# A change to a kernel

A Trainium2 kernel in Tile. Each change is traced through the code before it is run; then its result is given, and at the end why.

## The inputs

From the reference program:

~~~python
D_MODEL = 2048
BATCH = 1
SEQ = 512
DEPTH = 2
SSM_WIDTH = D_MODEL // 2
SSM_GROUP = 16
SSM_GROUPS = SSM_WIDTH // SSM_GROUP
SSM_STATE = 64
ATTN_WIDTH = D_MODEL - SSM_WIDTH
HEAD_DIM = 64
ATTN_HEADS = ATTN_WIDTH // (2 * HEAD_DIM)
MIX_WIDTH = SSM_WIDTH + ATTN_WIDTH
IN_WIDTH = 2 * SSM_WIDTH + 4 * ATTN_WIDTH
ROPE_THETA = 10000.0
Q_BLOCK = 128
NORM_EPS = 1e-6
DT_MIN = 1e-3
DT_MAX = 1e-1
kernel_name = "hybrid_s5_diffattn_adaln_trunk"
~~~

The reference program's inputs, by name, type and shape:

~~~text
x: float32 [1, 512, 2048]
c: float32 [1, 2048]
positions: int32 [1, 512]
norm_g: float32 [2, 2048]
w_ada: float32 [2, 2048, 6144]
b_ada: float32 [2, 6144]
w_in: float32 [2, 2048, 6144]
w_out: float32 [2, 2048, 2048]
ssm_a_re: float32 [2, 64, 64]
ssm_a_im: float32 [2, 64, 64]
ssm_b_re: float32 [2, 64, 64, 16]
ssm_b_im: float32 [2, 64, 64, 16]
ssm_c_re: float32 [2, 64, 16, 64]
ssm_c_im: float32 [2, 64, 16, 64]
ssm_d: float32 [2, 64, 16]
ssm_log_step: float32 [2, 64]
w_glu: float32 [2, 1024, 2048]
b_glu: float32 [2, 2048]
lam_q1: float32 [2, 64]
lam_k1: float32 [2, 64]
lam_q2: float32 [2, 64]
lam_k2: float32 [2, 64]
sub_g: float32 [2, 128]
final_g: float32 [2048]
~~~

## The kernel

This version passes the check below. Parts that the changes do not touch are left out, as marked.

~~~python
import math
from contextlib import ExitStack
import numpy as np
import concourse.bass as bass
import concourse.tile as tile
from concourse import mybir
from concourse._compat import with_exitstack
F32 = mybir.dt.float32
F32R = mybir.dt.float32r
BF16 = mybir.dt.bfloat16
I32 = mybir.dt.int32
AF = mybir.ActivationFunctionType
ALU = mybir.AluOpType
AX = mybir.AxisListType
DEPTH = 2
D = 2048
S = 512
P = 128
KT = D // P
NG = 64
EPS = 1e-6
NEG = -1.0e30
MAGIC = 12582912.0
PP_NG = 0
PP_BA = PP_NG + DEPTH * 16
PP_BG = PP_BA + DEPTH * 32
PP_SG = PP_BG + DEPTH * 16
PP_C = PP_SG + DEPTH
PP_ARE = PP_C + 16
PP_AIM = PP_ARE + DEPTH * NG
PP_W = PP_AIM + DEPTH * NG
CS_ID = 0
CS_MASK = CS_ID + P
CS_INVF = CS_MASK + P
CS_SG1 = CS_INVF + 1
CS_SG2 = CS_SG1 + 1
CS_SGR = CS_SG2 + 1
CS_TAP = CS_SGR + 1
CS_W = CS_TAP + P
UL = 32 + 16 + 48 + 16 + 32
NR = 2
NH = 4
SHARED = 8192
SIDE = 2560
WARM = 80
def idle(n):
    for _ in range(3 * n):
        yield
class Prog:
    def __init__(self, ctx, tc, io):
# ... lines 51 to 53 left out
        sp = ctx.enter_context(tc.tile_pool(name="sb", bufs=1))
        pp = ctx.enter_context(tc.tile_pool(name="ps", bufs=1, space=bass.MemoryType.PSUM))
        dp = ctx.enter_context(tc.tile_pool(name="dr", bufs=1, space=bass.MemoryType.DRAM))
        self.sp = sp
        self.hth = sp.tile([P, KT, S], F32R, name="hth")
        self.htl = sp.tile([P, KT, S], F32R, name="htl")
        self.hi = [sp.tile([P, 1024], F32R, name=f"hi{i}") for i in range(NH)]
        self.lo = [sp.tile([P, 1024], F32R, name=f"lo{i}") for i in range(NH)]
        self.TOT = 52992 - 2 * KT * S - 2 * NH * 1024 - SHARED - SIDE
        self.sb = sp.tile([P, self.TOT], F32, name="sb")
        self.top = 0
        self.bank = [pp.tile([P, 512], F32, name=f"bk{i}") for i in range(8)]
        self.sc = self.bank[5:7]
        self.uD = [dp.tile([1024, 512], F32, name=f"uD{i}") for i in range(DEPTH)]
        self.yD = [dp.tile([NG, P, 64], F32, name=f"yD{i}") for i in range(DEPTH)]
        self.kD = [dp.tile([112 + NG * 2048], F32, name=f"kD{i}") for i in range(DEPTH)]
        self.vD = [dp.tile([S, 1024], F32, name=f"vD{i}") for i in range(DEPTH)]
        self.yaD = [dp.tile([8, P, 512], F32, name=f"yaD{i}") for i in range(DEPTH)]
        self.xD = dp.tile([S, D], F32, name="xD")
        self.zD = [dp.tile([8, P, 512], F32, name=f"zD{i}") for i in range(DEPTH)]
        self.csD = dp.tile([2, 32, 512], F32, name="csD")
# ... lines 75 to 77 left out
        self.steps = 0
        self.raw = [self.alloc(1024) for _ in range(NR)]
        self.raw_at, self.raw_used = {}, {}
        self.n_dma = self.n_split = self.n_done = 0
        self.n_units = DEPTH * UL
    def alloc(self, n):
        a = self.top
        self.top += n
        assert self.top <= self.TOT, (self.top, self.TOT)
        return a
    def v(self, off, n):
        return self.sb[:, off:off + n]
    def shared(self, n, dt, name):
        return self.sp.tile([P, n], dt, name=name, tag="shared")
    def side(self, dt, name):
        self.sd = self.sp.tile([P, SIDE], dt, name=name, tag="side")
    def v2(self, off, n):
        return self.sd[:, off:off + n]
    def act(self, out, in_, func, **kw):
        self.nc.scalar.activation(out=out, in_=in_, func=func, **kw)
    def tt(self, out, a, b, op):
        self.nc.vector.tensor_tensor(out=out, in0=a, in1=b, op=op)
    def ts(self, out, a, s1, op0, s2=None, op1=None):
        if op1 is None:
            self.nc.vector.tensor_scalar(out=out, in0=a, scalar1=s1, scalar2=None, op0=op0)
        else:
            self.nc.vector.tensor_scalar(out=out, in0=a, scalar1=s1, scalar2=s2, op0=op0, op1=op1)
    def stt(self, out, a, s, b, op0, op1):
        self.nc.vector.scalar_tensor_tensor(out=out, in0=a, scalar=s, in1=b, op0=op0, op1=op1)
    def dma(self, out, in_):
        self.nc.gpsimd.dma_start(out=out, in_=in_)
    def mm(self, out, l, r, a, z):
        return self.nc.tensor.matmul(out, lhsT=l, rhs=r, start=a, stop=z)
    def mm3(self, ps, lh, ll, rh, rl, first, last):
        self.mm(ps, lh, rh, first, False)
        self.mm(ps, lh, rl, False, False)
        self.mm(ps, ll, rh, False, last)
    def tr(self, out, in_):
        return self.nc.tensor.transpose(out, in_, self.ident)
    def exp_acc(self, out, x, t, w):
        k, r, p = t
        M = ALU.mult
        A = ALU.add
# ... lines 121 to 137 left out
    def sincos(self, co, si, x, t):
        n, z, s, c, q = t
        M = ALU.mult
        A = ALU.add
# ... lines 142 to 171 left out
    def rsqrt(self, y, x, t):
        for _ in self.rsqrt_ops(y, x, t):
            pass
    def rsqrt_ops(self, y, x, t):
        M = ALU.mult
# ... lines 177 to 190 left out
    def cmul(self, orr, oi, ar, ai, br, bi, t):
        M = ALU.mult
        self.tt(orr, ar, br, M)
        self.tt(t, ai, bi, M)
        self.tt(orr, orr, t, ALU.subtract)
        yield from idle(1)
        self.tt(oi, ar, bi, M)
        self.tt(t, ai, br, M)
        self.tt(oi, oi, t, ALU.add)
    def step(self, pe=None, evac=None, units=1, first=False):
        self.steps += 1
        if first:
            self._evacs()
        due = [f for n, f in self.deferred if n <= self.steps]
# ... lines 205 to 217 left out
    def _evacs(self):
        evacs, self.evacs = self.evacs, []
        for f in evacs:
            f()
    def spawn(self, prio, g, early=False):
        if not early:
            next(g)
        self.bg.append((prio, g))
        self.bg.sort(key=lambda e: e[0])
    def busy(self, g):
        return any(e[1] is g for e in self.bg)
    def _phase(self):
        for e in list(self.bg):
            try:
                next(e[1])
            except StopIteration:
                self.bg.remove(e)
    def later(self, n, f):
        self.deferred.append((self.steps + n, f))
    def drain(self, g):
        while self.busy(g):
            self.step(units=0)
    def raw_of(self, u):
        return self.raw_at.get(u, self.raw[u % NR])
    def stream_ahead(self, most=99):
        nc = self.nc
        while True:
            moved = False
            u = self.n_dma
            if u < self.n_units and self.raw_used.get(self.raw_of(u), -1) < self.n_split:
                self.raw_used[self.raw_of(u)] = u
                nc.sync.dma_start(out=self.v(self.raw_of(u), 1024), in_=self.io["w"][u])
                self.n_dma += 1
                moved = True
            if most and self.n_split < self.n_dma and self.n_split < self.n_done + NH:
                most -= 1
                u = self.n_split
                raw = self.v(self.raw_of(u), 1024)
                h = self.hi[u % NH]
                self.act(h, raw, AF.Copy)
                self.tt(self.lo[u % NH], raw, h.bitcast(F32), ALU.subtract)
                self.n_split += 1
                moved = True
            if not moved:
                return
    def unit(self, u):
        assert self.n_done <= u < self.n_split, (self.n_done, u, self.n_split)
        return self.hi[u % NH], self.lo[u % NH]
class Names:
    pass
def build(ctx, tc, io):
    q = Prog(ctx, tc, io)
    nc = q.nc
    M, A, SUB = ALU.mult, ALU.add, ALU.subtract
    v = q.v
    bank = q.bank
    hth, htl = q.hth, q.htl
    cst = q.alloc(CS_W)
    par = q.alloc(PP_W)
    q.ident = v(cst + CS_ID, P)
    idm = v(q.alloc(128), 128).bitcast(BF16)
    idb, maskb = idm[:, 0:P], idm[:, P:]
    ones = v(q.alloc(P), P)
    cos_o, sin_o = q.alloc(512), q.alloc(512)
    COS, SIN = v(cos_o, 512), v(sin_o, 512)
    cs_o = q.alloc(16)
    mod_o = [(q.alloc(16), q.alloc(16)) for _ in range(DEPTH)]
    lam_o = q.alloc(DEPTH)
    sgl_o = q.alloc(DEPTH)
    bgh_o = q.alloc(DEPTH * 8)
    small_o = q.alloc(64)
    aRaw = [q.alloc(1024) for _ in range(2)]
    aAcc = q.alloc(512)
    R5 = q.alloc(4416)
    RA = q.top
    RAN = q.TOT - q.top
    v2 = q.v2
    def pc(col, n=1):
        return v(par + col, n)
    def cc(col, n=1):
        return v(cst + col, n)
    def layout(base, limit, **sizes):
        r = Names()
        o = base
        for name, (count, n) in sizes.items():
            got = []
            for _ in range(count):
                got.append(o)
                o += n
            setattr(r, name, got if count > 1 else got[0])
        assert o <= base + limit, (o - base, limit)
        return r
    ra = layout(RA, RAN, x=(2, 512), za=(2, 512), v=(1, 512), p0=(1, 768), p1=(1, 1024),
                wt0=(1, 384), wt1=(1, 512), of=(1, 512), sw=(1, 512), sm=(2, 32))
    ra.p, ra.wt = [ra.p0, ra.p1], [ra.wt0, ra.wt1]
    qa_o, kb_o, kl_o = [0, 512], [1024, 1536], 2048
    s5 = layout(R5, 4416, U=(2, 512), BE=(2, 384), K=(2, 128), D=(2, 128), PR=(1, 512),
                PI=(1, 512), GR=(1, 512), GI=(1, 512), A8=(1, 64))
    s5.g1, s5.g2 = s5.GR, s5.GI
    s5.run = (((v2, 0, 0, 7), (v2, 2048, 7, 1)), ((v, ra.of, 0, 7), (v2, 2192, 7, 1)))
    s5.A, s5.T = ra.p[0], ra.wt[0] - 128
    s5.tab = [RA + 2048 + 64 * i for i in range(24)]
    s5.tw = RA + 3584
    sh = layout(0, SHARED, X=(1, NG * 65), A=(1, 1024), B=(2, 1024))
    gl = layout(R5, 4416, gate=(1, D), g=(2, 512), zs=(2, 512))
    yst_o = [RA + 2048 + 512 * i for i in range(8)]
    no = layout(RA, RAN, xn=(3, D), ssq=(4, 8), t=(4, 4))
    no.hf, no.ot = [0, 512], [1024, 1536]
    ut_o = no.ot
    fg_o = no.xn[2]
    vst_o = [no.xn[0] + 512 * i for i in range(4)]
    ada_o = [RA, RA + 1024]
    nc.sync.dma_start(out=v(cst, CS_W), in_=io["cst"])
    nc.sync.dma_start(out=v(par, PP_W), in_=io["par"])
    xt = [q.shared(4 * D, F32, "x0")]
    q.side(F32, "sd0")
    def xv(st, c0=0, n=D):
        return xt[0][:, st * D + c0:st * D + c0 + n]
    x_in = io["x"]
    for st in range(4):
        nc.sync.dma_start(out=xv(st), in_=x_in[st * P:(st + 1) * P, :])
    nc.vector.memset(ones, 1.0)
    nc.vector.tensor_copy(out=idb, in_=cc(CS_ID, P))
    nc.vector.tensor_copy(out=maskb, in_=cc(CS_MASK, P))
    t16 = v(small_o, 16)
    q.act(t16, pc(PP_C, 16), AF.Tanh, scale=0.5)
    q.stt(v(cs_o, 16), t16, 1.0, pc(PP_C, 16), A, M)
    q.ts(v(cs_o, 16), v(cs_o, 16), 0.5, M)
    def setup_gen():
        yield from idle(6)
        tw = [v(RA + 128 * i, 128) for i in range(10)]
        posi = v(RA + 1280, 128).bitcast(I32)
        for b in range(4):
            q.dma(posi[b * 32:(b + 1) * 32, :], io["positions"][0, b * 128:(b + 1) * 128].partition_broadcast(32))
        lv = v(RA + 1408, DEPTH * 256)
        q.dma(lv, io["lam"].partition_broadcast(P))
        yield from idle(2)
        nc.vector.tensor_copy(out=tw[0], in_=posi)
        q.ts(tw[0], tw[0], cc(CS_INVF), M)
        yield from idle(1)
        yield from q.sincos(tw[6], tw[7], tw[0], tw[1:6])
        yield from idle(1)
        for b in range(4):
            for i, w in enumerate((tw[6], tw[7])):
                q.dma(q.csD[i, :, b * 128:(b + 1) * 128], w[b * 32:(b + 1) * 32, :])
        yield from idle(2)
        for b in range(4):
            for i, w in enumerate((COS, SIN)):
                q.dma(w[b * 32:(b + 1) * 32, :], q.csD[i])
        lv4 = lv.rearrange("p (l f d) -> p l f d", l=DEPTH, f=4)
        lp = v(RA + 128, DEPTH * 128)
        lp4 = lp.rearrange("p (l f d) -> p l f d", l=DEPTH, f=2)
        q.tt(lp4, lv4[:, :, 0:2, :], lv4[:, :, 2:4, :], M)
        ls = v(small_o + 16, 2 * DEPTH)
        nc.vector.tensor_reduce(out=ls, in_=lp.rearrange("p (a d) -> p a d", d=64), axis=AX.X, op=A)
        le = v(small_o + 20, 2 * DEPTH)
        yield from q.exp_acc(le, ls, [v(small_o + 24 + 4 * i, 4) for i in range(3)], 4)
        for l in range(DEPTH):
            li = 0.8 - 0.6 * math.exp(-0.3 * l)
            q.tt(v(lam_o + l, 1), v(small_o + 20 + 2 * l, 1), v(small_o + 21 + 2 * l, 1), SUB)
            q.ts(v(lam_o + l, 1), v(lam_o + l, 1), li, A, -1.0, M)
            q.ts(v(sgl_o + l, 1), pc(PP_SG + l), 0.5 * (1.0 - li), M)
            q.ts(v(bgh_o + 8 * l, 8), pc(PP_BG + 16 * l + 8, 8), 0.5, M)
        zz = v(RA + 1024, 112)
        nc.vector.memset(zz[0:1, :], 0.0)
        for l in range(DEPTH):
            q.dma(q.kD[l][0:112].unsqueeze(0), zz[0:1, :])
        yield from idle(2)
        q.ts(SIN, SIN, cc(CS_SGR), M)
    def ada_acc(raw, h, acc=None, first=False):
        for k in range(2):
            kk = 2 * h + k
            t = raw[:, 512 * k:512 * k + 512]
            a = v(aAcc, 512) if acc is None else acc[k]
            if kk == 0 or first:
                q.ts(a, t, v(cs_o + kk, 1), M)
            else:
                q.stt(a, t, v(cs_o + kk, 1), a, M, A)
    def ada_sum(c):
        b = bank[4]
        if c < 8:
            for k in range(4):
                q.mm(b[:, k:k + 1], v(aAcc + P * k, P), ones[:, 0:1], True, True)
        else:
            q.mm(b, ones, v(aAcc, 512), True, True)
    def ada_out(l, c):
        b = bank[4]
        if c < 8:
            k0 = 4 * (c % 4)
            f_o, s_o = mod_o[l]
            bb = pc(PP_BA + 32 * l + 16 * (c // 4) + k0, 4)
            if c < 4:
                q.tt(v(s_o + k0, 4), b[:, 0:4], bb, A)
            else:
                q.tt(v(f_o + k0, 4), b[:, 0:4], bb, A)
                q.stt(v(f_o + k0, 4), v(f_o + k0, 4), 1.0, pc(PP_NG + 16 * l + k0, 4), A, M)
        else:
            g0 = gl.gate + (c - 8) * 512
            q.tt(v(g0, 512), b, v(g0, 512), A)
    def ada_gen(l, chunks, ring, per, gate=False, late=0):
        units = [(c, h) for c in chunks for h in range(8)]
        def load(i):
            if i < len(units):
                c, h = units[i]
                nc.sync.dma_start(out=v(ring[i % len(ring)], 1024), in_=io["wada"][l, c, h])
        if gate:
            q.dma(v(gl.gate, D), io["bgate"][l].partition_broadcast(P))
        for i in range(len(ring)):
            load(i)
        yield
        yield
        yield
        def acc(i, n):
            for k in range(i, i + n):
                ada_acc(v(ring[k % len(ring)], 1024), units[k][1])
                load(k + len(ring))
        i = 0
        while i < len(units):
            c, h = units[i]
            n = per if isinstance(per, int) else per[i // 8]
# ... lines 438 to 447 left out
            if h + n == 8:
                if i == len(units):
                    yield from idle(late)
                yield
# ... lines 452 to 458 left out
    def norm_ops(st, ncol):
        y, xx, t = (v(no.t[i] + st, 1) for i in range(3))
        nc.vector.tensor_reduce(out=xx, in_=v(no.ssq[st], ncol), axis=AX.X, op=A)
        yield
        q.ts(xx, xx, 1.0 / D, M, EPS, A)
        yield
        yield from q.rsqrt_ops(y, xx, t)
    def norm_stats(st, ncol):
        for _ in norm_ops(st, ncol):
            pass
        return v(no.t[0] + st, 1)
    woven = [iter(())]
    def hb_norm(st):
        q.act(v(no.xn[st % 3], D), xv(st), AF.Copy, scale=v(no.t[0] + st, 1))
    TB = (7, 0, 1, 4)
    def hb_trans(xn, tb):
        for kb in range(4):
            for k in range(4):
                q.tr(bank[tb[kb]][:, k * P:(k + 1) * P], xn[:, (4 * kb + k) * P:(4 * kb + k + 1) * P])
    def hb_scale(l, kbs=range(4)):
        f_o, s_o = mod_o[l]
        for kb in kbs:
            for k in range(4):
                kk = 4 * kb + k
                t, x = v2(512 * kb + k * P, P), bank[TB[kb]][:, k * P:(k + 1) * P]
                if kb % 2 == 0:
                    q.act(t, x, AF.Identity, scale=v(f_o + kk, 1), bias=v(s_o + kk, 1))
                else:
                    q.ts(t, x, v(f_o + kk, 1), M, v(s_o + kk, 1), A)
                    next(woven[0], 0)
    def hb_split(st, kbs=(0, 2, 1, 3)):
        for kb in kbs:
            dh = hth[:, 4 * kb:4 * kb + 4, st * P:(st + 1) * P]
            dl = htl[:, 4 * kb:4 * kb + 4, st * P:(st + 1) * P]
            hf3 = v2(512 * kb, 512).rearrange("p (k s) -> p k s", k=4)
            q.act(dh, hf3, AF.Copy)
            q.tt(dl, hf3, dh.bitcast(F32), SUB)
            next(woven[0], 0)
    S5 = [Names() for _ in range(DEPTH)]
    for o in S5:
        o.d = o.u = o.r = o.v = 0
        o.done = o.read = False
    def s5_load_be(l, j, lo):
        q.dma(v(s5.BE[j % 2], 384), io["be"][l, j, :, lo:lo + 384])
    def s5_load_u(l, j):
        src = q.uD[l][j * P:(j + 1) * P, :].rearrange("(g q) (s c) -> (q s) g c", q=16, c=64)
        q.dma(v(s5.U[j % 2], 512).rearrange("p (g c) -> p g c", c=64), src)
    def tab3(o):
        return v(o, 512).rearrange("p (g t) -> p g t", t=8)
    def s5_prep(l):
        T = [v(x, 64) for x in s5.tab]
        are, aim = pc(PP_ARE + NG * l, NG), pc(PP_AIM + NG * l, NG)
        lst, step, xr, th, er, co, si = T[0:7]
        q.dma(lst, io["lstep"][l].partition_broadcast(P))
# ... lines 513 to 521 left out
        PR, PI, GR, GI, TW = (tab3(x) for x in (s5.PR, s5.PI, s5.GR, s5.GI, s5.tw))
# ... lines 523 to 528 left out
        q.tt(den, den, t0, A)
        nc.vector.reciprocal(out=den, in_=den)
        yield from idle(1)
        q.tt(fr, nr, are, M)
# ... lines 533 to 539 left out
        yield from idle(1)
        nc.vector.tensor_copy(out=PR[:, :, 0], in_=a1r)
        nc.vector.tensor_copy(out=PI[:, :, 0], in_=a1i)
        for n in (1, 2, 4):
            ar = PR[:, :, n - 1].unsqueeze(2).to_broadcast([P, NG, n])
            ai = PI[:, :, n - 1].unsqueeze(2).to_broadcast([P, NG, n])
            yield from q.cmul(PR[:, :, n:2 * n], PI[:, :, n:2 * n], ar, ai, PR[:, :, 0:n], PI[:, :, 0:n], TW[:, :, 0:n])
            yield from idle(1)
        nc.vector.tensor_copy(out=GR[:, :, 0], in_=fr)
        nc.vector.tensor_copy(out=GI[:, :, 0], in_=fi)
        frb = fr.unsqueeze(2).to_broadcast([P, NG, 7])
        fib = fi.unsqueeze(2).to_broadcast([P, NG, 7])
# ... lines 552 to 555 left out
    def s5_gen(l):
        o = S5[l]
        GR, GI = tab3(s5.GR), tab3(s5.GI)
        s5_load_be(l, 0, 0)
        q.dma(v(s5.D[0], 128), io["ssm_d"][l, 0:P].partition_broadcast(P))
        yield from idle(1)
        nc.vector.memset(o.X[:, :, 0], 0.0)
        yield from idle(1)
        IC = [[None] * 8 for _ in range(2)]
        for i in range(2):
            for f, a, g0, n in s5.run[i]:
                t = f(a, 144 * n).rearrange("p (g e) -> p g e", e=144)
                q.act(t[:, :, 0:P], q.ident.unsqueeze(1).to_broadcast([P, n, P]), AF.Copy)
                for g in range(n):
                    IC[i][g0 + g] = t[:, g]
        yield from idle(1)
        def place(g):
            return (q.sc + [bank[4]])[g // 3], (P if g >= 6 else 0) + (g % 3) * 144
        def wide(b):
            n = 3 if b < 2 else 2
            o0 = P if b == 2 else 0
            return (q.sc + [bank[4]])[b][:, o0:o0 + 144 * n].rearrange("p (g e) -> p g e", e=144)
        def built(j):
            kk = v(s5.K[j % 2], 128)
# ... lines 580 to 588 left out
            for b in range(3):
                w3 = wide(b)
                g0, n = 3 * b, w3.shape[1]
                q.act(o.B[j % 2][:, P * g0:P * (g0 + n)].rearrange("p (g e) -> p g e", e=P), w3[:, :, 0:P], AF.Copy)
            o.r = j + 1
        for j in range(8):
# ... lines 595 to 599 left out
            R = o.A[j % 2]
# ... lines 601 to 619 left out
            for g in range(8):
                b, c0 = place(g)
                q.mm(b[:, c0:c0 + 144], R[:, g * P:(g + 1) * P], IC[j % 2][g], True, True)
            yield
        while o.v < 6:
# ... lines 625 to 629 left out
    def s5_state_gen(l):
        o = S5[l]
        todo = got = 0
        while o.v < 8:
            yield
            if todo > o.v:
                j = o.v
                q.act(o.X[:, 8 * j:8 * j + 8, 1:65], bank[3].rearrange("p (g c) -> p g c", c=64), AF.Copy)
                o.v = j + 1
            if got < 8 and o.d > got and o.v >= got - 1:
                s5_load_u(l, got)
                got += 1
                def there(n=got):
                    o.u = n
# ... lines 644 to 646 left out
            if j < 8 and o.u > j and o.r > j:
                U = v(s5.U[j % 2], 512)
                for g in range(8):
                    q.mm(bank[3][:, g * 64:(g + 1) * 64], o.B[j % 2][:, g * P:(g + 1) * P],
                         U[:, g * 64:(g + 1) * 64], True, True)
                todo = j + 1
            yield
        X = o.X
        PR, PI = tab3(s5.PR), tab3(s5.PI)
# ... lines 656 to 668 left out
        def load_m(j):
            base = q.kD[l][16384 * j:16384 * (j + 1)]
            src = bass.AP(base.tensor, base.offset, [[16, P], [2048, 8], [1, P]])
            q.dma(o.B[j % 2].rearrange("p (g f) -> p g f", g=8), src)
# ... lines 673 to 676 left out
        def gelu(j):
            b = bank[3 - j % 2]
            g1, g2 = v(s5.g1, 512), v(s5.g2, 512)
            q.act(g1, b, AF.Square)
            q.act(g1, g1, AF.Copy, scale=0.044715, bias=1.0)
            q.tt(g1, g1, b, M)
            q.act(g1, g1, AF.Tanh, scale=math.sqrt(2.0 / math.pi))
            q.stt(g2, g1, 1.0, b, A, M)
            dst = q.yD[l][8 * j:8 * j + 8].rearrange("g r c -> r g c")
            q.dma(dst, g2.rearrange("p (g c) -> p g c", c=64))
        for j in range(8):
# ... lines 688 to 692 left out
            O = o.A[j % 2]
# ... lines 694 to 707 left out
            U = v(s5.U[j % 2], 512)
            for g in range(8):
                q.mm(b[:, g * 64:(g + 1) * 64], Mb[:, g], U[:, g * 64:(g + 1) * 64], True, False)
                q.mm(b[:, g * 64:(g + 1) * 64], O[:, g * P:(g + 1) * P], X[:, 8 * j + g, 0:64], False, True)
            yield
        o.read = True
        yield
        gelu(7)
        o.done = True
        yield
        yield
    def attn_gen(l, h):
        n = h % 2
        V, Z = v(ra.v, 512), v(ra.za[n], 512)
        KL = v2(kl_o, 512)
        OF = v(ra.of, 512)
# ... lines 724 to 728 left out
        def pt(i):
            return v(ra.p[i % 2], 1024 if i % 2 else 768).rearrange("p (m k) -> p m k", m=2)
        def scores(i):
            N = (i + 1) * P
            assert S5[l].r == 8
            for m in range(2):
                qa, r = v2(qa_o[m] + i * P, P), slice(64 * m, 64 * m + 64)
                q.mm(q.sc[m][:, 0:N], qa, v2(kb_o[m], N), True, False)
                q.mm(q.sc[m][:, 0:N], qa[r], KL[r, 0:N], False, False)
                q.mm(q.sc[m][:, i * P:N], idb, maskb, False, True)
        def softmax(i):
            N = (i + 1) * P
            assert S5[l].read
            for m in range(2):
                nc.vector.tensor_reduce(out=nmx[:, m:m + 1], in_=q.sc[m][:, 0:N], axis=AX.X, op=ALU.max)
            q.ts(nmx, nmx, -0.125, M)
            for m in range(2):
                q.act(pt(i)[:, m, 0:N], q.sc[m][:, 0:N], AF.Exp, scale=0.125, bias=nmx[:, m:m + 1],
                      accum_out=ssum[:, 2 * i + m:2 * i + m + 1])
        def mix(i):
            N = (i + 1) * P
            nc.vector.reciprocal(out=ngc, in_=s1[:, i, 1:2])
            q.stt(ngc, s1[:, i, 0:1], v(lam_o + l, 1), ngc, M, M)
            q.stt(pt(i)[:, 0, 0:N], pt(i)[:, 1, 0:N], ngc, pt(i)[:, 0, 0:N], M, A)
        def turn(i):
            for j in range(i + 1):
                q.tr(bank[7][:, j * P:(j + 1) * P], pt(i)[:, 0, j * P:(j + 1) * P])
        def turned(i):
            assert S5[l].done
            N = (i + 1) * P
            q.act(v(ra.wt[i % 2], N), bank[7][:, 0:N], AF.Copy)
        def values(i):
            assert S5[l].done
            b = bank[2][:, i * P:(i + 1) * P]
            for j in range(i + 1):
                q.mm(b, v(ra.wt[i % 2] + j * P, P), V[:, j * P:(j + 1) * P], j == 0, j == i)
        def valued(i):
            oi = OF[:, i * P:(i + 1) * P]
            q.act(oi, bank[2][:, i * P:(i + 1) * P], AF.Copy)
            q.act(v(ra.wt[i % 2], P), oi, AF.Square, accum_out=ssq[:, i:i + 1])
        for t in range(10):
            if t == 1:
                q.dma(V.rearrange("p (j e) -> p j e", j=4),
                      q.vD[l][:, h * P:(h + 1) * P].rearrange("(j p) e -> p j e", p=P))
            if 0 <= t - 2 < 4:
                mix(t - 2)
            if t == 8:
                nc.vector.reciprocal(out=t_a, in_=s1[:, :, 0])
                q.tt(t_b, t_a, t_a, M)
                q.tt(t_b, t_b, ssq, M)
                q.ts(t_b, t_b, 1.0 / P, M, EPS, A)
                q.rsqrt(t_c, t_b, ssq)
                q.tt(t_c, t_c, t_a, M)
                for i in range(4):
                    q.act(OF[:, i * P:(i + 1) * P], OF[:, i * P:(i + 1) * P], AF.Copy, scale=t_c[:, i:i + 1])
            yield
            for lag, f in ((3, turned), (4, valued), (1, softmax)):
                if 0 <= t - lag < 4:
                    f(t - lag)
            if t == 9:
                q.stt(Z, bank[2], v(sgl_o + l, 1), Z, M, M)
                q.dma(q.yaD[l][h], Z)
            yield
            for lag, f in ((0, scores), (3, values), (2, turn)):
                if 0 <= t - lag < 4:
                    f(t - lag)
            if t == 8:
                for i in range(4):
                    q.tr(bank[2][:, i * P:(i + 1) * P], OF[:, i * P:(i + 1) * P])
            yield
    ring = [v(a, 1024) for a in aRaw + [R5, R5 + 1024, RA, RA + 1024, RA + 4096, RA + 5120]] + [v2(no.ot[0], 1024)]
    order = [(c, h) for c in range(8) for h in range(8)]
    acc2 = ((v(aAcc, 512), v2(2048, 512)), (COS, SIN))
    PEH = {c: (3, 6) if c % 2 else (3,) for c in range(8)}
    PEH[0] = tuple(range(8))
    FB = (2, 3, 5, 6)
    FU = (7, 0)
    def first_load(i):
        if i < len(order):
            c, h = order[i]
            nc.sync.dma_start(out=ring[i % len(ring)], in_=io["wada"][0, c, h])
    row_o = no.hf[0]
    def first_out(c):
        f_o, s_o = mod_o[0]
        for o, b0, c0 in ((f_o, 16, 0), (s_o, 0, 2)):
            d = v(o + 2 * c, 2)
            q.tt(d, bank[4][:, 4 * c + c0:4 * c + c0 + 2], pc(PP_BA + b0 + 2 * c, 2), A)
        d = v(f_o + 2 * c, 2)
        q.stt(d, d, 1.0, pc(PP_NG + 2 * c, 2), A, M)
    def first_mod(k):
        f_o, s_o = mod_o[0]
        x = xT[:, :, k, :]
        t = v2(no.hf[k % 2], 512)
        hi, lo = hth[:, k], htl[:, k]
        f, sft = v(f_o + k, 1), v(s_o + k, 1)
        q.act(t.rearrange("p (s c) -> p s c", s=4), x, AF.Identity, scale=f, bias=sft)
        q.act(hi, t, AF.Copy)
        q.tt(lo, t, hi.bitcast(F32), SUB)
    def first_rows(c):
        wh, wl = q.unit(3 * (c // 2) + 2 * (c % 2))
        for st in range(4):
            for k in range(2):
                kk = 2 * c + k
                q.mm3(bank[FB[st]], hth[:, kk, st * P:(st + 1) * P], htl[:, kk, st * P:(st + 1) * P],
                      wh[:, k * 512:(k + 1) * 512], wl[:, k * 512:(k + 1) * 512], kk == 0, kk == KT - 1)
        q.n_done += 1 - c % 2
    def first_ucols(c, a):
        wh, wl = q.unit(3 * (c // 2) + 1)
        for k in range(2):
            kk = 2 * c + k
            c0 = (kk % 4) * 256 + a * P
            q.mm3(bank[FU[a]], wh[:, c0:c0 + P], wl[:, c0:c0 + P], hth[:, kk], htl[:, kk], kk == 0, kk == KT - 1)
        if a == 1:
            q.n_done += 2 * (c % 2)
    def first_part(i):
        c, h = order[i]
        r = ring[i % len(ring)]
        if h in PEH[c]:
            for a in range(2):
                q.mm(bank[1][0:1, :], v(cs_o + 2 * h + a, 1), r[:, 512 * a:512 * a + 512], h == PEH[c][0] and a == 0, len(PEH[c]) == 8 and h == 7 and a == 1)
        else:
            ada_acc(r, h, acc2[c % 2], h == min(set(range(8)) - set(PEH[c])))
        first_load(i + len(ring))
    def first_sum(c):
        for a in range(2 if len(PEH[c]) < 8 else 0):
            q.mm(bank[1][0:1, :], ones[:, 0:1], acc2[c % 2][a], False, a == 1)
    def first_turn(c):
        row = v2(row_o, 512)[0:1, :]
        q.act(row, bank[1][0:1, :], AF.Copy)
        for k in range(4):
            q.mm(bank[4][:, 4 * c + k:4 * c + k + 1], row[:, P * k:P * k + P], ones[0:1, 0:1], True, True)
    for i in range(len(ring)):
        first_load(i)
    q.stream_ahead(0)
    prep = s5_prep(0)
    def more_prep(n):
        for _ in range(3 * n):
            next(prep, 0)
    for i in range(WARM):
        q.mm(bank[1][:, 0:256], idb, idm, True, True)
    more_prep(10)
    for st in range(4):
        q.act(hth[:, 4 * st:4 * st + 4].rearrange("p k s -> p (k s)"), xv(st), AF.Square, accum_out=v(no.ssq[st], 1))
    y4, x4, t4 = (v(no.t[i], 4) for i in range(3))
    q.ts(x4, v(no.ssq[0], 32).rearrange("p (s c) -> p s c", c=8)[:, :, 0], 1.0 / D, M, EPS, A)
    q.rsqrt(y4, x4, t4)
    xT = xt[0].rearrange("p (s k c) -> p s k c", s=4, k=KT)
    def x_norm(st):
        q.act(xv(st), xv(st), AF.Copy, scale=y4[:, st:st + 1])
    todo = []
    at = [0]
    def parts(n):
        for _ in range(n):
            i = at[0]
            if i == len(order):
                return
            c, h = order[i]
            at[0] += 1
            if i % 16 in (9, 10) or i > 16 and i % 16 == 1:
                q.stream_ahead(1)
            if todo and h == 4:
                todo.pop(0)()
            first_part(i)
            if h == 7:
                first_sum(c)
    parts(4)
    x_norm(0)
    for st in range(4):
        tb = ((0, 2, 3, 5), (6, 7, 0, 2))[st % 2]
        if st < 3:
            x_norm(st + 1)
        hb_trans(xv(st), tb)
        for kb in range(4):
            q.act(xv(st, 512 * kb, 512), bank[tb[kb]], AF.Copy)
        parts(1)
    more_prep(99)
    for c in range(8):
        parts(8 * c + 8 - at[0])
        if todo:
            todo.pop(0)()
        parts(2)
        if c == 7:
            q.stream_ahead(1)
        first_turn(c)
        if todo:
            todo.pop(0)()
        first_out(c)
        for k in (2 * c, 2 * c + 1):
            first_mod(k)
        todo += [lambda c=c: first_rows(c), lambda c=c: first_ucols(c, 0), lambda c=c: first_ucols(c, 1)]
    while todo:
        todo.pop(0)()
    rot = [0]
    def next_bank():
        rot[0] += 1
        return bank[rot[0] % 2]
    vn = [0]
    def layer(l):
        u0 = l * UL
        last = l == DEPTH - 1
        o = S5[l]
        def rows3(b, st, wh, wl, kks, w, first, fin):
            for k, kk in enumerate(kks):
                q.mm3(b, hth[:, kk, st * P:(st + 1) * P], htl[:, kk, st * P:(st + 1) * P],
                      wh[:, k * w:(k + 1) * w], wl[:, k * w:(k + 1) * w],
                      first and k == 0, fin and k == len(kks) - 1)
        def v_out(b, st, cb):
            t = v2(ut_o[vn[0] % 2], 256)
            vn[0] += 1
            q.act(t, b, AF.Copy)
            q.dma(q.vD[l][st * P:(st + 1) * P, cb * 256:(cb + 1) * 256], t)
        VB = (2, 7, 0, 1, 5, 6) if l == 0 else (0, 1, 2, 7, 5, 6)
        def v_bank(st, cb):
            i = 4 * (cb - (2 if l == 0 else 1)) + st
            assert i < 4 or o.r == 8
            return bank[VB[i % 6]][:, 0:256]
        def v_step(un, cb, kc):
            def pe():
                wh, wl = q.unit(un)
                for st in (2, 3, 1, 0) if l > 0 and cb == 1 and kc == 0 else range(4):
                    rows3(v_bank(st, cb), st, wh, wl, range(4 * kc, 4 * kc + 4), 256, kc == 0, kc == 3)
            def evac():
                for st in range(4):
                    v_out(v_bank(st, cb), st, cb)
            q.step(pe, evac if kc == 3 else None)
        def u_out(j, b):
            ut = v2(ut_o[j % 2], 512)
            q.act(ut.rearrange("p (s c) -> p s c", s=8),
                  b.rearrange("p (c s) -> p s c", s=8)[:, ::-1, :], AF.Copy)
            q.dma(q.uD[l][j * P:(j + 1) * P, :], ut)
            def there():
                o.d = j + 1
            q.later(2, there)
        def start_s5():
            t = q.shared(SHARED, F32, f"ss{l}")
            o.X = t[:, sh.X:sh.X + NG * 65].rearrange("p (g c) -> p g c", c=65)
            o.A = [t[:, sh.A:sh.A + 1024], v(s5.A, 1024)]
            o.T = v(s5.T, 1024)
            o.B = [t[:, b:b + 1024] for b in sh.B]
            o.gen = s5_gen(l)
            o.sgen = s5_state_gen(l)
            q.spawn(1, o.gen, True)
            q.spawn(2, o.sgen, True)
        start_s5()
        phase = Names()
        phase.out = False
        def ada_chain():
            if not last:
                yield from ada_gen(l + 1, (4, 5), aRaw, 1)
            while not o.done:
                yield from idle(1)
            yield from ada_gen(l, (8, 9, 10, 11), aRaw, 1, True)
            if not last:
                yield from ada_gen(l + 1, (0, 1), aRaw, 1)
                while not phase.out:
                    yield from idle(1)
                yield from ada_gen(l + 1, (2, 3, 6, 7), aRaw + ada_o, 2)
        if l == 0:
            q.spawn(5, setup_gen(), True)
        rest = ada_chain()
        q.spawn(3, rest, True)
        def col_units(un, b, lh, ll, kn=KT, evac=None):
            nu = kn // 8
            for hf in range(nu):
                def pe():
                    wh, wl = q.unit(un + hf)
                    for k in range(8):
                        kk = 8 * hf + k
                        q.mm3(b, wh[:, k * P:(k + 1) * P], wl[:, k * P:(k + 1) * P], lh[:, kk], ll[:, kk],
                              kk == 0, kk == kn - 1)
                q.step(pe, evac if hf == nu - 1 else None)
            return un + nu
        if l == 0:
            def first_out():
                for st in range(4):
                    t = v(vst_o[st], 512)
                    q.act(t, bank[FB[st]], AF.Copy)
                    q.dma(q.vD[0][st * P:(st + 1) * P, 0:512], t)
            q.evacs += [lambda: u_out(0, bank[FU[0]]), lambda: u_out(1, bank[FU[1]]), first_out]
# ... lines 1008 to 1019 left out
            def z_out(j=j, b=b):
                zs = v(ra.za[j % 2], 512)
                q.act(zs, b, AF.Tanh, scale=0.5)
                q.stt(zs, zs, 1.0, b, A, M)
                q.dma(q.zD[l][j], zs)
            un = col_units(un, b, hth, htl, evac=z_out)
        def rope(kind):
            x, sw = v(ra.x[kind], 512), v(ra.sw, 512)
            q.tt(x, x, COS, M)
            q.tt(sw, sw, SIN, M)
            q.tt(x, x, sw, A)
        def qk_split(kind):
            x = v(ra.x[kind], 512)
            for m in range(2):
                r, far = slice(64 * m, 64 * m + 64), slice(64 - 64 * m, 128 - 64 * m)
                if kind == 0:
                    kb = v2(kb_o[m], 512)
                    q.act(kb[r], x[r], AF.Copy)
                    q.act(kb[far], x[r], AF.Copy)
                    q.tt(v2(kl_o, 512)[r], x[r], kb[r].bitcast(F32), SUB)
                else:
                    qa = v2(qa_o[m], 512)
                    q.act(qa[r], x[r], AF.Copy)
                    q.tt(qa[far], x[r], qa[r].bitcast(F32), SUB)
        def glu_gen(hgth, hgtl):
            y4 = q.yD[l].rearrange("g (s e) c -> g s e c", e=16)
            stage = gl.g + gl.zs
            def load(j):
                for e in range(2):
                    nc.sync.dma_start(
                        out=v(stage[j % 4], 512)[64 * e:64 * e + 64, :].rearrange("p (s c) -> p s c", c=64),
                        in_=y4[:, :, 2 * j + e, :])
# ... lines 1052 to 1054 left out
            for j in range(8):
                g = v(stage[j % 4], 512)
                q.act(hgth[:, j], g, AF.Copy, scale=0.5)
                q.stt(hgtl[:, j], g, 0.5, hgth[:, j].bitcast(F32), M, SUB)
                if j < 4:
# ... lines 1060 to 1062 left out
        for h in range(8):
            if h == 6:
                assert o.done and not q.busy(o.gen) and not q.busy(o.sgen)
                gt = q.shared(8192, F32R, f"gt{l}").rearrange("p (a k s) -> p a k s", a=2, k=8)
                hgth, hgtl = gt[:, 0], gt[:, 1]
                gg = glu_gen(hgth, hgtl)
                q.spawn(4, gg, True)
            for kind in range(3):
                b = next_bank()
                def qk_out(b=b, kind=kind):
                    x, sw = v(ra.x[kind], 512), v(ra.sw, 512)
                    q.act(x, b, AF.Copy)
                    for a in range(4):
                        nc.sync.dma_start(out=sw[a * 32:(a + 1) * 32, :], in_=x[(a ^ 1) * 32:((a ^ 1) + 1) * 32, :])
                    q.later(2 - kind, lambda: rope(kind))
                    q.later(3 - kind, lambda: qk_split(kind))
                def za_out(b=b, h=h):
                    z = v(ra.za[h % 2], 512)
                    q.act(z, b, AF.Tanh, scale=0.5)
                    q.stt(z, z, 1.0, b, A, M)
                    q.spawn(0, attn_gen(l, h))
# ... lines 1084 to 1086 left out
        def next_of_3():
            turns[0] += 1
            return bank[(0, 1, 3)[turns[0] % 3]]
        def z_load(j):
            q.dma(v(gl.zs[j % 2], 512), q.zD[l][j])
        def ys_split(j):
            t = v(gl.g[j % 2], 512)
            q.act(hth[:, j], t, AF.Copy, scale=0.25)
            q.stt(htl[:, j], t, 0.25, hth[:, j].bitcast(F32), M, SUB)
        def ya_load():
            for k in range(8):
                nc.sync.dma_start(out=v(yst_o[k], 512), in_=q.yaD[l][k])
        def ya_split(k):
            t = v(yst_o[k], 512)
            q.act(hth[:, 8 + k], t, AF.Copy)
            q.tt(htl[:, 8 + k], t, hth[:, 8 + k].bitcast(F32), SUB)
        z_load(0)
        z_load(1)
        for j in range(8):
# ... lines 1106 to 1111 left out
            def a_out(j=j, ysr=ysr, zs=zs, ba=ba):
                q.stt(ysr, ba.rearrange("p (s c) -> p c s", s=8), pc(PP_BG + 16 * l + j),
                      zs.rearrange("p (c s) -> p c s", s=8), A, M)
            def b_out(j=j, ysr=ysr, th=zs, bb=bb):
                q.act(th, bb, AF.Tanh, scale=0.5, bias=v(bgh_o + 8 * l + j, 1))
                q.stt(ysr, th.rearrange("p (s c) -> p c s", s=8), 1.0, ysr, A, M)
                ys_split(j)
                if j < 6:
                    z_load(j + 2)
# ... lines 1121 to 1124 left out
            if j >= 6:
                q.evacs.append(lambda j=j: [ya_split(k) for k in range(4 * (j - 6) + 2, 4 * (j - 6) + 4)])
        phase.out = True
        q.side(F32, f"sd{l + 1}")
        if not last:
            def later_prep():
                yield from idle(2)
                yield from s5_prep(l + 1)
            prep = later_prep()
            q.spawn(4, prep, True)
        xt[0] = q.shared(4 * D, F32, f"x{l + 1}")
        xs = x_in if l == 0 else q.xD
        for st in range(4):
            nc.gpsimd.dma_start(out=xv(st), in_=xs[st * P:(st + 1) * P, :])
        def out_evac(b, st, cb, c0, w):
            t = v2(no.ot[st % 2] if cb < 4 else 2048 + 256 * (st % 2), w)
            x = xv(st, c0, w)
            q.tt(t, b, v(gl.gate + c0, w), M)
            q.tt(x, x, t, A)
            q.act(t, x, AF.Square, accum_out=v(no.ssq[st] + cb, 1))
        for cb in range(4):
            w = 512 if cb < 3 else 256
            c0 = 512 * cb
            bs = [bank[i][:, 0:w] for i in ((0, 1, 2, 3), (5, 6, 7, 0), (1, 2, 3, 5), (6, 7, 0, 1))[cb]]
            nu = 8 if cb < 3 else 4
            kp = 16 // nu
            for hh in range(nu):
                def pe():
                    wh, wl = q.unit(un)
                    for st in range(4):
                        rows3(bs[st], st, wh, wl, range(hh * kp, (hh + 1) * kp), w, hh == 0, hh == nu - 1)
                def evac(bs=bs, cb=cb, c0=c0, w=w):
                    for st in range(4):
                        out_evac(bs[st], st, cb, c0, w)
                q.step(pe, evac if hh == nu - 1 else None, first=cb > 0 and hh == 0)
                un += 1
        assert not q.busy(rest) and (last or not q.busy(prep))
        if not last:
            q.raw_at = {un + 6: aRaw[0], un + 7: aRaw[1]}
        c0 = 1792
        LB = (2, 3, 5, 6)
        if last:
            q.dma(v(fg_o, D), io["final_g"].partition_broadcast(P))
        def last_cols(st, hh):
            wh, wl = q.unit(un + hh)
            rows3(bank[LB[st]][:, 0:256], st, wh, wl, range(4 * hh, 4 * hh + 4), 256, hh == 0, hh == 3)
        def row_out(st):
            out_evac(bank[LB[st]][:, 0:256], st, 4, c0, 256)
            if not last:
                nc.gpsimd.dma_start(out=q.xD[st * P:(st + 1) * P, :], in_=xv(st))
        def row_norm(st):
            norm_stats(st, 5)
            hb_norm(st)
        def row_fin(st):
            row_out(st)
            y = norm_stats(st, 5)
            xn = v(no.xn[st % 2], D)
            q.stt(xn, xv(st), y, v(fg_o, D), M, M)
            nc.sync.dma_start(out=io["out"][st * P:(st + 1) * P, :], in_=xn)
        def cols(st):
            q.step(lambda: [last_cols(st, hh) for hh in range(4)], units=0)
        def turn_rows(st):
            q.step(lambda: hb_trans(v(no.xn[st % 3], D), TB), units=0)
        if last:
            for st in range(3):
# ... lines 1190 to 1212 left out
        if last:
            q.step(units=0)
            return
        u1 = u0 + UL
        def v_rows(st, hh):
            wh, wl = q.unit(u1 + hh)
            rows3(bank[LB[st]][:, 0:256], st, wh, wl, range(4 * hh, 4 * hh + 4), 256, hh == 0, hh == 3)
        def v_rows_out(st):
            t = v2(2048 + 256 * (st % 2), 256)
            q.act(t, bank[LB[st]][:, 0:256], AF.Copy)
            q.dma(q.vD[l + 1][st * P:(st + 1) * P, 0:256], t)
        q.evacs += [lambda: [None for _ in woven[0]], lambda: hb_norm(2), lambda: row_out(3),
# ... lines 1225 to 1238 left out
def trunk(ctx: ExitStack, tc: tile.TileContext, io):
    with tc.manual_schedule():
        build(ctx, tc, io)
def _layout(x, c, positions, norm_g, w_ada, b_ada, w_in, w_out, ssm_a_re, ssm_a_im, ssm_b_re, ssm_b_im,
# ... lines 1243 to 1248 left out
    def put_cols(u, m):
        for h in range(m.shape[0] // 1024):
            w[u + h] = m[h * 1024:(h + 1) * 1024].reshape(8, P, P).transpose(1, 0, 2).reshape(P, 1024)
        return u + m.shape[0] // 1024
    for l in range(DEPTH):
        u = l * UL
# ... lines 1255 to 1257 left out
        def put_v(u, cb):
            m = wv[:, :, 256 * cb:256 * (cb + 1)].reshape(4, 4, P, 256)
            w[u:u + 4] = m.transpose(0, 2, 1, 3).reshape(4, P, 1024)
            return u + 4
        if l == 0:
            wu = wi[:, 0:256].reshape(KT, P, 256)
# ... lines 1264 to 1305 left out
    def pk(a):
        return a.reshape(-1, P).T
    par = np.empty((P, PP_W), f)
    par[:, PP_NG:PP_BA] = pk(norm_g)
    par[:, PP_BA:PP_BG] = pk(np.ascontiguousarray(b_ada[:, 0:2 * D]))
    par[:, PP_BG:PP_SG] = pk(b_glu)
    par[:, PP_SG:PP_C] = pk(sub_g)
# ... lines 1313 to 1326 left out
    cst[:, CS_SGR] = np.where(r % 64 < 32, -1.0, 1.0)
    return dict(
        x=np.ascontiguousarray(x[0]), positions=np.ascontiguousarray(positions), w=w,
        wada=wada.reshape(DEPTH, 12, 8, P, 1024), be=be.reshape(DEPTH, 8, P, 512), par=par, cst=cst,
# ... lines 1331 to 1334 left out
def kernel(**inputs):
# ... lines 1336 to 1341 left out
    for name, a in arrays.items():
        a = np.ascontiguousarray(a)
        feed[f"in_{name}"] = a
        io[name] = nc.dram_tensor(f"in_{name}", a.shape, mybir.dt.from_np(a.dtype), kind="ExternalInput").ap()
    io["out"] = nc.dram_tensor("out_0", (S, D), F32, kind="ExternalOutput").ap()
# ... lines 1347 to 1351 left out
~~~

## The check

Each version is built for the chip and then run in the instruction-level simulator with its race detector on. The run must end, and the outputs must be finite and agree with the reference within bounds. A version can fail by a data race, a semaphore race, a deadlock, NaN or inf, wrong values, a read of memory that it has not written, or a refusal by the build. The simulator fills memory that was never written with NaN and refuses most reads of bytes that still belong to an earlier tile. Tile gives a tile its slot at its first write; tiles of one tag take their slots in the order in which the code first writes them, while other ready work may be reordered; a deadlock over slots is found when the kernel is built. The race detector takes semaphore waits and drains, with what follows from them, as order. Queue order serves between TensorE's matmuls and transposes, except in the row-tile case below; on another engine it does not order a compute instruction's write after an earlier compute instruction's read, whatever the distance. It also counts as data races, when nothing orders them, two engines on one PSUM bank and 32-partition quadrant, reads included; two matmuls from different row tiles of one tiling mode into one bank and quadrant; and two Pool instructions in which different Q7 cores both read or both write the same 16 partitions, the cores being counted from each operand's start partition. A wait on an engine's compute instruction covers its earlier compute instructions. Most reads of SBUF or PSUM bytes last written under another tensor's name are refused, padding included.

## Change 1, to the kernel above

~~~diff
--- before.py
+++ after.py
@@ -278,6 +278,7 @@
     idm = v(q.alloc(128), 128).bitcast(BF16)
     idb, maskb = idm[:, 0:P], idm[:, P:]
     ones = v(q.alloc(P), P)
+    zero = v(q.alloc(2), 2).bitcast(BF16)
     cos_o, sin_o = q.alloc(512), q.alloc(512)
     COS, SIN = v(cos_o, 512), v(sin_o, 512)
     cs_o = q.alloc(16)
@@ -337,6 +338,7 @@
     for st in range(4):
         nc.sync.dma_start(out=xv(st), in_=x_in[st * P:(st + 1) * P, :])
     nc.vector.memset(ones, 1.0)
+    nc.vector.memset(zero, 0.0)
     nc.vector.tensor_copy(out=idb, in_=cc(CS_ID, P))
     nc.vector.tensor_copy(out=maskb, in_=cc(CS_MASK, P))
     t16 = v(small_o, 16)
@@ -807,12 +809,18 @@
         if i < len(order):
             c, h = order[i]
             nc.sync.dma_start(out=ring[i % len(ring)], in_=io["wada"][0, c, h])
-    row_o = no.hf[0]
+    def first_bank(c):
+        return bank[(1, 4)[c % 2]]
+    def first_cols(c, t, rhs, first, fin):
+        if first:
+            q.mm(first_bank(c)[:, 0:4], idb, zero, True, False)
+        for k in range(4):
+            q.mm(first_bank(c)[:, k:k + 1], t[:, P * k:P * k + P], rhs, False, fin and k == 3)
     def first_out(c):
         f_o, s_o = mod_o[0]
         for o, b0, c0 in ((f_o, 16, 0), (s_o, 0, 2)):
             d = v(o + 2 * c, 2)
-            q.tt(d, bank[4][:, 4 * c + c0:4 * c + c0 + 2], pc(PP_BA + b0 + 2 * c, 2), A)
+            q.tt(d, first_bank(c)[:, c0:c0 + 2], pc(PP_BA + b0 + 2 * c, 2), A)
         d = v(f_o + 2 * c, 2)
         q.stt(d, d, 1.0, pc(PP_NG + 2 * c, 2), A, M)
     def first_mod(k):
@@ -845,18 +853,14 @@
         r = ring[i % len(ring)]
         if h in PEH[c]:
             for a in range(2):
-                q.mm(bank[1][0:1, :], v(cs_o + 2 * h + a, 1), r[:, 512 * a:512 * a + 512], h == PEH[c][0] and a == 0, len(PEH[c]) == 8 and h == 7 and a == 1)
+                first_cols(c, r[:, 512 * a:512 * a + 512], v(cs_o + 2 * h + a, 1),
+                           h == PEH[c][0] and a == 0, len(PEH[c]) == 8 and h == 7 and a == 1)
         else:
             ada_acc(r, h, acc2[c % 2], h == min(set(range(8)) - set(PEH[c])))
         first_load(i + len(ring))
     def first_sum(c):
         for a in range(2 if len(PEH[c]) < 8 else 0):
-            q.mm(bank[1][0:1, :], ones[:, 0:1], acc2[c % 2][a], False, a == 1)
-    def first_turn(c):
-        row = v2(row_o, 512)[0:1, :]
-        q.act(row, bank[1][0:1, :], AF.Copy)
-        for k in range(4):
-            q.mm(bank[4][:, 4 * c + k:4 * c + k + 1], row[:, P * k:P * k + P], ones[0:1, 0:1], True, True)
+            first_cols(c, acc2[c % 2][a], ones[:, 0:1], False, a == 1)
     for i in range(len(ring)):
         first_load(i)
     q.stream_ahead(0)
@@ -909,7 +913,6 @@
         parts(2)
         if c == 7:
             q.stream_ahead(1)
-        first_turn(c)
         if todo:
             todo.pop(0)()
         first_out(c)
~~~

### Trace

1. The diff, hunk by hunk.
- Hunk 1: `zero = v(q.alloc(2), 2).bitcast(BF16)`, a [128, 4] bf16 view of two fp32 columns in `sb`; every later `alloc` moves up by 8 bytes per partition.
- Hunk 2: `nc.vector.memset(zero, 0.0)` after the memset of `ones`.
- Hunk 3: `row_o` goes; `first_bank(c)` gives bank 1 for even c and bank 4 for odd c; `first_cols` writes columns 0:4 of it; `first_out` reads columns 0:2 and 2:4 of it rather than `4 * c + c0` of bank 4.
- Hunk 4: `first_part` and `first_sum` call `first_cols`; `first_turn` (ACT copy of a bank 1 row, four K=1 matmuls into bank 4) goes.
- Hunk 5: the call of `first_turn(c)` goes.

2. Space in `sb`. TOT = 52992 - 16384 - 8192 - 8192 - 2560 = 17664 columns. Printed allocations: raw 2048, constants 388, parameters 402, idm 128, ones 128, zero 2, COS/SIN 1024, cs 16, mod 64, lam, sgl and bgh 20, small 64, aRaw 2048, aAcc 512, R5 4416, together 11260. RAN is therefore 6404 columns, 25616 bytes. `ra` needs 1024+1024+512+768+1024+384+512+512+512+64 = 6336, or 25344 bytes, and `no` needs 6144+32+16 = 6192. The 272 spare bytes are enough. The hand-placed ranges end at RA+6144 (`ring`, `yst_o`), also inside. Lines 75 to 77 are left out, but every printed layout keeps its assertion with 68 columns to spare.

3. Does the 8-byte shift break an alignment? All moved views are fp32, int32 or bf16, and the Trainium skill asks that an operand start at a multiple of its element size. Eight bytes satisfies 4 and 2.

4. Operand legality of the opening product: `q.mm(first_bank(c)[:, 0:4], idb, zero, True, False)`. The stationary operand `idb` is [128, 128] bf16, the moving one [128, 4] bf16, the output [128, 4] fp32 in PSUM: K=128, M=128, N=4. Both inputs are bf16. `idb` is written by `tensor_copy` and `zero` by the memset, both before the WARM loop and before `parts(4)`. The memset covers all four elements of all 128 partitions, so no NaN enters the zero product.

5. Operands of the column products: `t[:, P * k:P * k + P]` is [128, 128] fp32 from the ring or the accumulator, `rhs` is [128, 1] fp32 and the output [128, 1]. `ada_sum` has the same shape: `q.mm(b[:, k:k + 1], v(aAcc + P * k, P), ones[:, 0:1], True, True)`. bf16 and fp32 matmuls mix in one group, but each is legal by itself and accumulates fp32 in PSUM.

6. Do the values match? The removed code formed row[m] = sum over p of cs[p]·r[p, m] and then put row[128k + m'] in partition m' of column k. The new one forms, at partition m' and column k, the sum of r[p, 128k + m']·cs[p]. These are the same numbers. For `first_sum` the rhs is ones over the DVE partials, again the same sum.

7. Written-bits. Could a column overwrite rather than add, or could one column's start wipe another's? Only the zero product has start. By the Trainium skill it clears the whole 2 KiB bank over the quadrants written, here all four, and sets the bits on its own columns 0:4, with data zero. All later products have start False and find the bits set, so they add. No other start may fall on that bank before `first_out(c)`. The WARM products on bank 1 precede `parts(4)`; `hb_trans` uses (0,2,3,5) and (6,7,0,2); FB is (2,3,5,6), FU (7,0). None is 1 or 4, and the neighbouring chunk uses the other bank.

8. The loops by hand. c=0: PEH[0] is 0..7. i=0, a=0 has `first` true; i=7, a=1 has `fin` true; the remaining fourteen calls have neither. `parts(4)` covers 0..3 and the four `parts(1)` cover 4..7. `first_sum(0)` runs zero trips. `parts(0)`, then `parts(2)` does i=8, 9: c=1, h=0, 1, which are not in (3, 6), so only `ada_acc`. `first_out(0)` then reads bank 1.
c=1: h=3, a=0 starts bank 4; h=6 adds; h=7 runs `first_sum(1)` on (COS, SIN), ending with fin at a=1, k=3.
c=2: `parts(2)` after chunk 1 touches only h=0, 1; h=3 restarts bank 1, well after `first_out(0)` in program order.
c=7: `parts(2)` meets `i == len(order)` and returns; `first_out(7)` reads bank 4 columns 0:4.

9. The stop flag falls only on k == 3, so columns 0 to 2 are read without a stop on them. Is that a fault? The Trainium skill says that `last_mm` behaves as 0x0, so no data depends on it. `scores` likewise stops only columns `i*P:N` and then reads `0:N`.

10. PSUM conflicts. The DVE read of bank 1 for even c may run beside TensorE, which is then on bank 4 or on the `todo` banks. Reuse of a bank two chunks later is a start product over 0:4, overlapping the columns that `first_out` read, so Tile's access tracking gives the write-after-read wait. RAW goes the same way: the products write exactly the columns read. After chunk 7, `next_bank` and VB use bank 1, and `ada_sum` and `place` use bank 4; these are the same tile objects, with the engines serialised per bank.

11. Row tiles: all new products use 128 rows and 128 columns. The K=1 products are gone, and there are no two row tiles here in one bank.

12. Waits that go with `first_turn`: PE to ACT on bank 1, ACT to PE on `row`, PE to DVE on bank 4. The new chain is PE to DVE on the chunk's own bank. `row` shared bytes with the `first_mod` buffer `v2(no.hf[k % 2], 512)`; that buffer is still written in full by ACT before its read. Did `row` supply the first write of tile `sd0`? No: the last ring entry `v2(no.ot[0], 1024)` is loaded by DMA earlier.

13. Ring reuse: `first_load(i + len(ring))` still follows the products of entry i. These read the same bytes, as stationary instead of moving operand, so the DMA waits on the same PE reads. `acc2[c % 2]` is restarted by DVE at chunk c+2, h=0, after `first_sum(c)` in program order; that is a tracked dependency.

14. Names: `zero`, `first_bank` and `first_cols` are defined before their first call; no printed line still uses `row_o` or `first_turn`.

15. Weighing. No fault was found. The riskiest access is the accumulation of four columns in one shared bank, closed by the single start over `[:, 0:4]` with `False` on every column product; next is bank reuse, closed by the alternation `(1, 4)[c % 2]` and by `first_out(c)` preceding h=3 of chunk c+2. The forecast is that the version passes.

Verdict before the run: it passes the check (chance of passing: 91 in 100).

### Result

The version passed the check.

## Why change 1 passed

A near version produced NaN or inf:

~~~text
NonfiniteError: sb_75 has 2 nan elements, 0.390625%
~~~

From that version to this one:

~~~diff
--- before.py
+++ after.py
@@ -279,4 +279,5 @@
     idb, maskb = idm[:, 0:P], idm[:, P:]
     ones = v(q.alloc(P), P)
+    zero = v(q.alloc(2), 2).bitcast(BF16)
     cos_o, sin_o = q.alloc(512), q.alloc(512)
     COS, SIN = v(cos_o, 512), v(sin_o, 512)
@@ -338,5 +339,4 @@
         nc.sync.dma_start(out=xv(st), in_=x_in[st * P:(st + 1) * P, :])
     nc.vector.memset(ones, 1.0)
-    zero = v(q.alloc(4), 4)
     nc.vector.memset(zero, 0.0)
     nc.vector.tensor_copy(out=idb, in_=cc(CS_ID, P))
@@ -814,5 +814,5 @@
     def first_cols(c, t, rhs, first, fin):
         if first:
-            q.mm(first_bank(c)[:, 0:4], idb, zero.bitcast(BF16)[:, 0:4], True, False)
+            q.mm(first_bank(c)[:, 0:4], idb, zero, True, False)
         for k in range(4):
             q.mm(first_bank(c)[:, k:k + 1], t[:, P * k:P * k + P], rhs, False, fin and k == 3)
~~~

The easiest place to break was the location of the four bf16 zeros. The opening product `q.mm(first_bank(c)[:, 0:4], idb, zero, True, False)` runs once per chunk, so the bytes must stay zero through the whole first phase. Here `zero = v(q.alloc(2), 2).bitcast(BF16)` stands before `RA = q.top`, so no hand-placed range from `RA` on covers it.

In the near version `zero = v(q.alloc(4), 4)` came after `RA = q.top`, so its columns were RA to RA+3, which also belong to `ring[4]`. The preload `for i in range(len(ring)): first_load(i)` puts `wada` data there after the memset and before `parts(4)`. The product then read two fp32 weight words per partition as four bf16 values; the low halves are arbitrary bits, and some encode NaN. The message fits: 2 of 512 is 0.390625%, and 128 × 4 is 512, so the reported elements are likely the moving operand itself. A NaN in it would spread over its PSUM column, since zero times NaN is NaN.

The deciding rule comes from the code: `v` slices one tile by offset, so an allocation made after `RA` is fixed shares bytes with the hand-placed ranges that start at `RA`. Tile orders those accesses but does not keep their values apart.

On a chip. No chip run of this version is shown, and a pass in the simulator leaves that open.

The trace in hindsight. Step 7 decided the accumulation: one start over `[:, 0:4]`, then only `False` products.
Step 2 is false in "every printed layout keeps its assertion with 68 columns to spare". `ra` has 6404 - 6336 = 68, but `s5` fills its 4416 exactly, with 0 spare; `R5` still reserves 4416, so nothing breaks. Step 2 is also false in "The hand-placed ranges end at RA+6144": `s5.run` places 7 × 144 = 1008 columns from `ra.of`, which is RA+5248, and so ends at RA+6256; that is still inside the 6404.
Step 4 is thin: it closes NaN on the memset alone and does not ask who later writes those bytes. Step 2's sum, with `zero` ahead of `RA`, holds that answer unstated.
Step 2 also notes lines 75 to 77 as left out; the build's success settles the space doubt. The result settles step 9's stop flags and step 10's bank reuse for the simulator.

To carry over. When a change adds a constant to a hand-laid buffer, check that its allocation precedes the line that fixes the base of the overlapping layouts, and that nothing writes those bytes between the memset and the last read.
